# A change to a kernel

A Trainium2 kernel in Tile. Each change is traced through the code before it is run; then its result is given, and at the end why.

## The inputs

From the reference program:

~~~python
D_MODEL = 1024
BATCH = 1
SEQ = 512
DEPTH = 2
MIX_WIDTH = D_MODEL
POOL_WIDTH = MIX_WIDTH // 2
POOL_WINDOWS = (2, 4, 8, 16)
POOL_GROUPS = len(POOL_WINDOWS)
POOL_GC = POOL_WIDTH // POOL_GROUPS
N_HEADS = 4
QK_NOPE = 128
QK_ROPE = 64
V_HEAD = 128
QK_HEAD = QK_NOPE + QK_ROPE
MLA_WIDTH = N_HEADS * V_HEAD
Q_LORA = 384
KV_LORA = 256
ROPE_THETA = 10000.0
SOFTMAX_SCALE = 1.0 / math.sqrt(QK_HEAD)
Q_BLOCK = 128
IN_COLS = POOL_WIDTH + Q_LORA + KV_LORA + QK_ROPE
D_FF = 2816
N_SUBLAYERS = 3
EPS = 1e-6
kernel_name = "hybrid_macaron_pool_mla_adaln"
_drawn_inputs = setup_inputs
def setup_inputs(seed: int = 0) -> dict:
    key = jax.random.key(seed)
    ks = jax.random.split(key, 24)
    f32 = jnp.float32
    nrm = lambda k, shape, s: (jax.random.normal(k, shape, f32) * s)
    gain = lambda k, shape: 1.0 + 0.05 * jax.random.normal(k, shape, f32)
    D, F, L = D_MODEL, D_FF, DEPTH
    x = jax.random.normal(ks[0], (BATCH, SEQ, D), f32)
    c = jax.random.normal(ks[1], (BATCH, D), f32)
    positions = jnp.broadcast_to(jnp.arange(SEQ, dtype=jnp.int32)[None, :], (BATCH, SEQ))
    return {
        "x": x,
        "c": c,
        "positions": positions,
        "ada_w": nrm(ks[2], (L, D, 3 * N_SUBLAYERS * D), 0.5 * D ** -0.5),
        "ada_b": nrm(ks[3], (L, 3 * N_SUBLAYERS * D), 0.01),
        "ffn1_norm": gain(ks[4], (L, D)),
        "ffn1_w_gate": nrm(ks[5], (L, D, F), D ** -0.5),
        "ffn1_w_up": nrm(ks[6], (L, D, F), D ** -0.5),
        "ffn1_w_down": nrm(ks[7], (L, F, D), F ** -0.5),
        "mix_norm": gain(ks[8], (L, D)),
        "w_in": nrm(ks[9], (L, D, IN_COLS), D ** -0.5),
        "pool_w": nrm(ks[10], (L, POOL_GROUPS, POOL_GC, POOL_GC), POOL_GC ** -0.5),
        "pool_scale": gain(ks[11], (L, POOL_WIDTH)),
        "q_a_norm": gain(ks[12], (L, Q_LORA)),
        "w_q_b": nrm(ks[13], (L, Q_LORA, N_HEADS * QK_HEAD), Q_LORA ** -0.5),
        "kv_a_norm": gain(ks[14], (L, KV_LORA)),
        "w_kv_b": nrm(ks[15], (L, KV_LORA, N_HEADS * (QK_NOPE + V_HEAD)), KV_LORA ** -0.5),
        "w_out": nrm(ks[16], (L, MIX_WIDTH, D), MIX_WIDTH ** -0.5),
        "ffn2_norm": gain(ks[17], (L, D)),
        "ffn2_w_gate": nrm(ks[18], (L, D, F), D ** -0.5),
        "ffn2_w_up": nrm(ks[19], (L, D, F), D ** -0.5),
        "ffn2_w_down": nrm(ks[20], (L, F, D), F ** -0.5),
        "final_norm": gain(ks[21], (D,)),
    }
def setup_inputs(seed=0):
    import zlib
    import numpy as np
    out = dict(_drawn_inputs(seed))
    spreads = {}
    factors = {'ada_b': 4.386,
     'ffn1_norm': 5.458,
     'mix_norm': 4.093,
     'pool_scale': 4.137,
     'q_a_norm': 8.0,
     'kv_a_norm': 8.0,
     'ffn2_norm': 5.238}
    for name, (base, spread) in spreads.items():
        noise = np.random.default_rng([zlib.crc32(name.encode()), seed]).standard_normal(out[name].shape)
        drawn = base * np.exp(spread * noise) if base else spread * noise
        out[name] = __import__('jax').numpy.asarray(drawn.astype(out[name].dtype))
    for name, factor in factors.items():
        out[name] = (out[name] * factor).astype(out[name].dtype)
    return out
~~~

## The kernel

This version passes the check below. Parts that the changes do not touch are left out, as marked.

~~~python
import math
from contextlib import ExitStack
import numpy as np
import concourse.bass as bass
import concourse.tile as tile
from concourse import mybir
from concourse.masks import make_identity
from concourse._compat import with_exitstack
F32 = mybir.dt.float32
F32R = mybir.dt.float32r
BF16 = mybir.dt.bfloat16
I32 = mybir.dt.int32
# ... lines 13 to 15 left out
P = 128
D = 1024
S = 512
L = 2
F = 2816
KD = D // P
NF = F // P
NH = 4
QL = 384
KVL = 256
EPS = 1e-6
SCALE = 1.0 / math.sqrt(192.0)
NEG = -1.0e30
V_ADAB = 0
V_N1 = 72
V_NM = 80
V_N2 = 88
V_QA = 96
V_KVA = 99
V_PS = 101
V_L = 105
V_FIN = 2 * V_L
V_INV = V_FIN + 8
NV = V_INV
PARTS = (7, 7, 8)
# ... lines 41 to 49 stand in the diff
MIX_OFF = {}
_o = 0
for _n, _w in MIX_UNITS:
    MIX_OFF[_n] = (_o, _w)
    _o += _w
MIX_W = _o
@with_exitstack
def trunk(ctx: ExitStack, tc: tile.TileContext, xT, c, pos, vec, cst, ada, wgu, wd, wmix, out):
    nc = tc.nc
# ... lines 59 to 65 stand in the diff
    small = ctx.enter_context(tc.tile_pool(name="small", bufs=4))
    ps = ctx.enter_context(tc.tile_pool(name="ps", bufs=8, space=bass.MemoryType.PSUM))
    uid = [0]
    def nm(s):
        uid[0] += 1
        return f"{s}_{uid[0]}"
    def bank(s="b"):
        return ps.tile([P, S], F32, tag="bank", name=nm(s))
    def atile(s="a", dt=F32R):
        return act.tile([P, S], dt, tag="act", name=nm(s))
    def ttile(s="t"):
        return tmp.tile([P, S], F32, tag="tmp", name=nm(s), bufs=6)
    x = []
    for k in range(KD):
        xt = xp.tile([P, S], F32, name=f"x{k}", tag=f"x{k}")
        nc.sync.dma_start(xt, xT[k * P:(k + 1) * P, :])
        x.append(xt)
    vec_sb = const.tile([P, NV], F32, name="vec_sb")
    nc.sync.dma_start(vec_sb, vec)
    cst_sb = const.tile([P, 2], F32, name="cst_sb")
    nc.sync.dma_start(cst_sb, cst)
    c_sb = const.tile([P, D], F32, name="c_sb")
    nc.sync.dma_start(c_sb, c.to_broadcast([P, D]))
    A.activation(c_sb, c_sb, AF.Silu)
    ident = const.tile([P, P], F32, name="ident")
    make_identity(nc, ident)
    identb = const.tile([P, P], BF16, name="identb")
    V.tensor_copy(identb, ident)
    ones = const.tile([P, P], F32, name="ones")
    V.memset(ones, 1.0)
    negm = const.tile([P, P], F32, name="negm")
    V.memset(negm, 0.0)
    G.affine_select(out=negm, in_=negm, pattern=[[-1, P]], compare_op=ALU.is_ge,
                    fill=NEG, base=0, channel_multiplier=1)
    negb = const.tile([P, P], BF16, name="negb")
    V.tensor_copy(negb, negm)
    cnt_i = const.tile([P, 16], I32, name="cnt_i")
    G.iota(cnt_i, pattern=[[1, 16]], base=1, channel_multiplier=0)
    rcnt = const.tile([P, 16], F32, name="rcnt")
    V.tensor_copy(rcnt, cnt_i)
    V.reciprocal(rcnt, rcnt)
    magic = const.tile([P, 4], I32, name="magic")
    V.memset(magic, 0x5F3759DF + 1)
    sinT = const.tile([P, S], F32, name="sinT")
    cosT = const.tile([P, S], F32, name="cosT")
    def rope_tables():
        pos_i = tmp.tile([P, S], I32, name="pos_i", tag="tmp", bufs=6)
        nc.sync.dma_start(pos_i, pos.to_broadcast([P, S]))
        ang = ttile("ang")
        V.tensor_copy(ang, pos_i)
        V.tensor_scalar(ang, ang, cst_sb[:, 0:1], None, op0=ALU.mult)
        rk = ttile("rk")
        MAGIC = 12582912.0
        V.tensor_scalar(rk, ang, 1.0 / (2.0 * math.pi), MAGIC, op0=ALU.mult, op1=ALU.add)
        V.tensor_scalar(rk, rk, MAGIC, None, op0=ALU.subtract)
        C1 = 6.25
        C2 = 17.0 / 512.0
        C3 = 2.0 * math.pi - C1 - C2
        for cc in (C1, C2, C3):
            V.scalar_tensor_tensor(ang, rk, -cc, ang, op0=ALU.mult, op1=ALU.add)
        PI = 3.1415925
        V.tensor_scalar(ang, ang, PI, -PI, op0=ALU.min, op1=ALU.max)
        A.activation(sinT, ang, AF.Sin)
        V.tensor_scalar(sinT, sinT, cst_sb[:, 1:2], None, op0=ALU.mult)
        V.scalar_tensor_tensor(rk, ang, -1.0, ang, op0=ALU.mult, op1=ALU.max)
        V.tensor_scalar(rk, rk, -1.0, math.pi / 2, op0=ALU.mult, op1=ALU.add)
        A.activation(cosT, rk, AF.Sin)
    raw_mod = {}
    mods = {}
# ... lines 135 to 141 stand in the diff
        dst = rm[j][:, g:g + 1] if g < 8 else rm[2][:, 2 * (g - 8) + j:2 * (g - 8) + j + 1]
        junk = tmp.tile([P, D], BF16, name=nm("junk"), tag="junk", bufs=1)
# ... lines 144 to 150 stand in the diff
        b0 = l * V_L + V_ADAB + s * 24
        vn = l * V_L + (V_N1, V_NM, V_N2)[s]
        a, e = ks.start, ks.stop
        V.tensor_tensor(sh[:, ks], rm[0][:, ks], vec_sb[:, b0 + a:b0 + e], op=ALU.add)
        V.scalar_tensor_tensor(am[:, ks], rm[1][:, ks], 1.0, vec_sb[:, b0 + 8 + a:b0 + 8 + e], op0=ALU.add, op1=ALU.add)
        V.tensor_tensor(am[:, ks], am[:, ks], vec_sb[:, vn + a:vn + e], op=ALU.mult)
    def ada_gate(l, s):
        gt = mod_tiles(l, s)[2]
        b0 = l * V_L + V_ADAB + s * 24
        V.tensor_tensor(gt, raw_mod[(l, s)][2], vec_sb[:, b0 + 16:b0 + 24], op=ALU.add)
        if s != 1:
            V.tensor_scalar(gt, gt, 0.5, None, op0=ALU.mult)
    def ada_step(n=1, fine=False):
        for _ in range(n):
            if not ada_q:
                return
            l, s, g, j = ada_q.pop(0)
            ada_block(l, s, g, j)
            if fine and g < 8 and j == 1:
                ada_ss(l, s, slice(g, g + 1))
            elif (g, j) == (7, 1):
                ada_ss(l, s, slice(0, 8))
            if (g, j) == (11, 1):
                ada_gate(l, s)
# ... lines 175 to 180 stand in the diff
            if s == 1:
                for n, w in MIX_UNITS:
                    units.append((("m", l, n), wmix[l][:, MIX_OFF[n][0]:MIX_OFF[n][0] + w], w))
            else:
                f = 2 * l + (s == 2)
                c0 = 0
                for h, nf in enumerate(PARTS):
                    for cc in range(c0, c0 + nf):
                        for j in range(2):
                            units.append((("gu", f, cc, j), wgu[f, cc, j], 1024))
                    for d in range(KD):
                        units.append((("d", f, h, d), wd[f, d][:, c0 * P:(c0 + nf) * P], nf * P))
                    c0 += nf
    order = {u[0]: i for i, u in enumerate(units)}
    split = {}
    nxt = [0]
    def prep(upto, lo_eng=None):
        while nxt[0] <= min(upto, len(units) - 1):
            key, src, w = units[nxt[0]]
            raw = wp.tile([P, 1024], F32, tag="raw", name=nm("raw"), bufs=4)
            nc.sync.dma_start(raw[:, :w], src)
            hi = wp.tile([P, 1024], F32R, tag="hi", name=nm("hi"), bufs=NW)
            lo = wp.tile([P, 1024], F32R, tag="lo", name=nm("lo"), bufs=NW)
            A.activation(hi[:, :w], raw[:, :w], AF.Copy)
            (lo_eng or V).tensor_tensor(lo[:, :w], raw[:, :w], hi[:, :w].bitcast(F32), op=ALU.subtract)
            split[key] = (hi, lo)
            nxt[0] += 1
# ... lines 208 to 227 stand in the diff
        V.tensor_tensor(y.bitcast(I32), y.bitcast(I32), magic[:, :w], op=ALU.add)
        q = small.tile([P, 4], F32, name=nm("vq"), tag="vq")[:, :w]
        for _ in range(3):
            V.tensor_tensor(q, y, y, op=ALU.mult)
# ... lines 232 to 242 stand in the diff
        dg = ttile("dg")[:, :nb * P]
# ... lines 244 to 256 stand in the diff
                return
# ... lines 258 to 275 stand in the diff
            A.activation(hi[:, ts], o, AF.Copy)
            V.tensor_tensor(lo[:, ts], o, hi[:, ts].bitcast(F32), op=ALU.subtract)
        else:
            A.activation(hi[:, ts], o, AF.Copy, scale=sc)
            V.scalar_tensor_tensor(lo[:, ts], o, sc, hi[:, ts].bitcast(F32), op0=ALU.mult, op1=ALU.subtract)
        return hi, lo
# ... lines 282 to 301 stand in the diff
                    hid[cc] = (atile("gh"), atile("gl"))
                hi, lo = hid[cc]
                n = ts.stop - ts.start
                sg = ttile("sg")[:, :n]
                A.activation(sg, og, AF.Silu)
                V.tensor_tensor(sg, sg, ou, op=ALU.mult)
                A.activation(hi[:, ts], sg, AF.Copy)
                V.tensor_tensor(lo[:, ts], sg, hi[:, ts].bitcast(F32), op=ALU.subtract)
            done = 0
            if h == 0:
                ws = [weights(("gu", f, cc, j), 0) for cc in range(n_first) for j in range(2)]
                for ts, os_ in first_group(ws, nrm, token_sets):
                    for cc in range(n_first):
                        evac(cc, os_[2 * cc], os_[2 * cc + 1], ts)
                done = n_first
            for cc in range(c0 + done, c0 + nf):
                wg, wu = weights(("gu", f, cc, 0)), weights(("gu", f, cc, 1))
                og, ou = bank("og"), bank("ou")
# ... lines 320 to 397 stand in the diff
        for b in (0, 64):
            V.tensor_tensor(t2[b:b + 32], o[b + 32:b + 64], sinT[b:b + 32], op=ALU.mult)
# ... lines 400 to 406 stand in the diff
            w = weights(("m", l, key))
            o = bank("oz")
# ... lines 409 to 424 stand in the diff
        V.tensor_tensor(krl, kr, krh.bitcast(F32), op=ALU.subtract)
        diffs = []
# ... lines 427 to 434 stand in the diff
                nx = ttile("pw")
                G.tensor_copy(nx[:, :sh], cur[:, :sh])
# ... lines 437 to 450 stand in the diff
            o = bank("okn")
            mm3([[(o, wk[0][:, k * 512 + h * P:k * 512 + (h + 1) * P], wk[1][:, k * 512 + h * P:k * 512 + (h + 1) * P],
                   kvn[k][0], kvn[k][1])] for k in range(2)])
            kn.append(split_ps(o))
        wv = weights(("m", l, "w_v"))
        vv = []
        for t in range(4):
            o = bank("ov")
            tb = slice(t * P, (t + 1) * P)
# ... lines 460 to 473 stand in the diff
            o = bank("oqr")
            mm3([[(o, w[0][:, k * 256 + u * P:k * 256 + (u + 1) * P], w[1][:, k * 256 + u * P:k * 256 + (u + 1) * P],
                   qn[k][0], qn[k][1])] for k in range(3)])
            r = rope(o)
            a, b = atile("qra"), atile("qrb")
            A.activation(a[0:64], r[0:64], AF.Copy, scale=SCALE)
            A.activation(b[64:128], r[64:128], AF.Copy, scale=SCALE)
# ... lines 481 to 486 stand in the diff
            o = bank("op")
            cs = slice(g * P, (g + 1) * P)
# ... lines 489 to 575 stand in the diff
    return v.reshape(-1, P).T
def kernel(**inputs):
    import concourse.bacc as bacc
    from concourse.bass_utils import run_bass_kernel_spmd
    a = {k: np.asarray(v) for k, v in inputs.items()}
    cc = np.ascontiguousarray
    xT = cc(a["x"][0].T)
    aw = a["ada_w"].reshape(L, D, 3, 3, 8, P)
    ss = aw[:, :, :, 0:2].transpose(0, 2, 4, 3, 5, 1)
    gg = aw[:, :, :, 2].reshape(L, D, 3, 4, 2, P).transpose(0, 2, 3, 4, 5, 1)
    ada = cc(np.concatenate([ss, gg], axis=2))
    vcols = []
    for l in range(L):
        vcols += [_cols(a["ada_b"][l]), _cols(a["ffn1_norm"][l]), _cols(a["mix_norm"][l]), _cols(a["ffn2_norm"][l]),
                  _cols(a["q_a_norm"][l]), _cols(a["kv_a_norm"][l]), _cols(a["pool_scale"][l])]
    vcols.append(_cols(a["final_norm"]))
    vec = cc(np.concatenate(vcols, axis=1))
    p = np.arange(P)
    cst = cc(np.stack([_inv_freq()[p % 32], np.where(p % 64 < 32, -1.0, 1.0).astype(np.float32)], axis=1))
    wgu, wd = [], []
    for l in range(L):
        for n in ("ffn1", "ffn2"):
            g = a[f"{n}_w_gate"][l].reshape(KD, P, NF, P)
            u = a[f"{n}_w_up"][l].reshape(KD, P, NF, P)
            wgu.append(np.stack([g, u]).transpose(3, 0, 2, 1, 4).reshape(NF, 2, P, 1024))
            d = a[f"{n}_w_down"][l].reshape(NF, P, KD, P)
            wd.append(d.transpose(2, 1, 0, 3).reshape(KD, P, NF * P))
    wgu, wd = cc(np.stack(wgu)), cc(np.stack(wd))
    wmix = []
    for l in range(L):
        wi = a["w_in"][l].reshape(KD, P, -1)
        def blk(cols):
            return wi[:, :, cols].transpose(1, 0, 2).reshape(P, KD * P)
# ... lines 609 to 615 left out
        for j in range(4):
            b[f"p_in{j}"] = blk(j * P + r(P))
        wk = a["w_kv_b"][l].reshape(2, P, NH, 2, P).transpose(3, 1, 0, 2, 4).reshape(2, P, 1024)
        b["w_k"], b["w_v"] = wk[0], wk[1]
        wq = a["w_q_b"][l].reshape(3, P, NH, 192).transpose(1, 0, 2, 3)
        b["w_qn0"] = wq[:, :, 0:2, :128].reshape(P, 768)
        b["w_qn1"] = wq[:, :, 2:4, :128].reshape(P, 768)
        b["w_qr"] = wq[..., 128:].reshape(P, 768)
        b["w_pool"] = a["pool_w"][l].transpose(1, 0, 2).reshape(P, 512)
        wo = a["w_out"][l].reshape(2, 4, P, 4, 256).transpose(0, 3, 2, 1, 4).reshape(2, 4, P, 1024)
        for u in range(4):
            b[f"wo_p{u}"], b[f"wo_a{u}"] = wo[0, u], wo[1, u]
        wmix.append(np.concatenate([b[n] for n, _ in MIX_UNITS], axis=1))
    wmix = cc(np.stack(wmix))
    arrays = {"xT": xT, "c": cc(a["c"]), "pos": cc(a["positions"]), "vec": vec, "cst": cst, "ada": ada,
              "wgu": wgu, "wd": wd, "wmix": wmix}
    nc = bacc.Bacc("TRN2", target_bir_lowering=False, num_devices=1)
    args = [nc.dram_tensor(f"in_{n}", v.shape, mybir.dt.from_np(v.dtype), kind="ExternalInput").ap()
            for n, v in arrays.items()]
    out = nc.dram_tensor("out_0", (D, S), F32, kind="ExternalOutput").ap()
    with tile.TileContext(nc) as tc:
        trunk(tc, *args, out)
    r = run_bass_kernel_spmd(nc, [{f"in_{n}": v for n, v in arrays.items()}], core_ids=[0])
    return np.ascontiguousarray(r.results[0]["out_0"].T).reshape(1, S, D)
~~~

## The check

Each version is built for the chip and then run in the instruction-level simulator with its race detector on. The run must end, and the outputs must be finite and agree with the reference within bounds. A version can fail by a data race, a semaphore race, a deadlock, NaN or inf, wrong values, a read of memory that it has not written, or a refusal by the build. The simulator fills memory that was never written with NaN and refuses most reads of bytes that still belong to an earlier tile. Tile gives a tile its slot at its first write; tiles of one tag take their slots in the order in which the code first writes them, while other ready work may be reordered; a deadlock over slots is found when the kernel is built.

## Change 1, to the kernel above

~~~diff
--- before.py
+++ after.py
@@ -41,9 +41,10 @@
 NW = 7
 AHEAD = 4
 NSW = 3
+NXA = 4
 MIX_UNITS = (
     [(n, 1024) for n in ("kv_in0", "kv_in1", "q_in0", "q_in1", "q_in2", "kr_in", "p_in0", "p_in1", "p_in2", "p_in3", "w_k", "w_v")]
-    + [("w_qn0", 768), ("w_qn1", 768), ("w_qr", 768), ("w_pool", 512)]
+    + [("w_qr", 768), ("w_qn0", 768), ("w_qn1", 768), ("w_pool", 512)]
     + [(f"wo_p{u}", 1024) for u in range(4)]
     + [(f"wo_a{u}", 1024) for u in range(4)]
 )
@@ -59,7 +60,7 @@
     V, A, G, T = nc.vector, nc.scalar, nc.gpsimd, nc.tensor
     const = ctx.enter_context(tc.tile_pool(name="const", bufs=1))
     xp = ctx.enter_context(tc.tile_pool(name="xp", bufs=1))
-    act = ctx.enter_context(tc.tile_pool(name="act", bufs=39))
+    act = ctx.enter_context(tc.tile_pool(name="act", bufs=37))
     wp = ctx.enter_context(tc.tile_pool(name="wp", bufs=2))
     adap = ctx.enter_context(tc.tile_pool(name="adap", bufs=2))
     tmp = ctx.enter_context(tc.tile_pool(name="tmp", bufs=2))
@@ -135,7 +136,7 @@
     ada_q = [(l, s, g, j) for l in range(L) for s in range(3) for g in range(12) for j in range(2)]
     def ada_block(l, s, g, j):
         if (l, s) not in raw_mod:
-            raw_mod[(l, s)] = [small.tile([P, 8], F32, name=nm("rmod"), tag=f"rmod{i}", bufs=2) for i in range(3)]
+            raw_mod[(l, s)] = [small.tile([P, 8], F32, name=nm("rmod"), tag=f"rmod{i}", bufs=3) for i in range(3)]
         rm = raw_mod[(l, s)]
         w = adap.tile([P, D], F32, tag="ada", name=nm("ada"), bufs=3)
         nc.sync.dma_start(w, ada[l, s, g, j])
@@ -144,7 +145,7 @@
         V.scalar_tensor_tensor(junk, w, 1.0, c_sb, op0=ALU.mult, op1=ALU.mult, accum_out=dst)
     def mod_tiles(l, s):
         if (l, s) not in mods:
-            mods[(l, s)] = [small.tile([P, 8], F32, name=nm("mod"), tag=f"mod{i}", bufs=2) for i in range(3)]
+            mods[(l, s)] = [small.tile([P, 8], F32, name=nm("mod"), tag=f"mod{i}", bufs=3) for i in range(3)]
         return mods[(l, s)]
     def ada_ss(l, s, ks):
         rm, (sh, am, _) = raw_mod[(l, s)], mod_tiles(l, s)
@@ -175,6 +176,22 @@
     def ada_until(l, s, g):
         while ada_q and ada_q[0] <= (l, s, g, 1):
             ada_step()
+    clock = [0.0]
+    hooks = []
+    def later(us, fn):
+        hooks.append((clock[0] + us, len(hooks), fn))
+    def tick():
+        while hooks:
+            h = min(hooks, key=lambda e: e[:2])
+            if h[0] > clock[0]:
+                return
+            hooks.remove(h)
+            h[2]()
+    def mm(o, w, m, start, stop):
+        n = m.shape[-1]
+        per = 4 if w.dtype == F32 or (w.dtype == F32R and n < 256) else 1
+        clock[0] += per * (n / 2400.0 + 0.0025)
+        T.matmul(o, w, m, start=start, stop=stop)
     units = []
     for l in range(L):
         for s in range(3):
@@ -208,20 +225,22 @@
     def weights(key, ahead=AHEAD):
         prep(order[key] + ahead)
         return split.pop(key)
-    def mm_hi(items, k, first):
-        for o, wh, wl, ah, al in items:
-            T.matmul(o, wh, ah, start=first, stop=False)
-        for o, wh, wl, ah, al in items:
-            T.matmul(o, wl, ah, start=False, stop=False)
-    def mm_lo(items, last):
-        for o, wh, wl, ah, al in items:
-            T.matmul(o, wh, al, start=False, stop=last)
-    def mm3(blocks):
+    def mm3(blocks, before_hi=None, before_lo=None):
         n = len(blocks)
-        for k in range(n):
-            mm_hi(blocks[k], k, k == 0)
-        for k in range(n):
-            mm_lo(blocks[k], k == n - 1)
+        for k, items in enumerate(blocks):
+            if before_hi:
+                before_hi(k)
+            for o, wh, wl, ah, al in items:
+                mm(o, wh, ah, k == 0, False)
+            for o, wh, wl, ah, al in items:
+                mm(o, wl, ah, False, False)
+            tick()
+        for k, items in enumerate(blocks):
+            if before_lo:
+                before_lo(k)
+            for o, wh, wl, ah, al in items:
+                mm(o, wh, al, False, k == n - 1)
+            tick()
     def rsqrt(a, w):
         y = small.tile([P, 4], F32, name=nm("vy"), tag="vy")[:, :w]
         V.tensor_scalar(y.bitcast(I32), a.bitcast(I32), 1, -1, op0=ALU.logical_shift_right, op1=ALU.bitwise_xor)
@@ -232,11 +251,11 @@
             V.scalar_tensor_tensor(q, q, -0.5, a, op0=ALU.mult, op1=ALU.mult)
             V.scalar_tensor_tensor(y, q, 1.5, y, op0=ALU.add, op1=ALU.mult)
         return y
-    def rms_rows(acc, n, t0, t1):
-        nb = (t1 - t0) // P
+    def rms_diag(acc, n, ts):
+        nb = (ts.stop - ts.start) // P
         st = bank("st")
         for i in range(nb):
-            T.matmul(st[:, i * P:(i + 1) * P], acc[:, t0 + i * P:t0 + (i + 1) * P], ones, start=True, stop=True)
+            mm(st[:, i * P:(i + 1) * P], acc[:, ts.start + i * P:ts.start + (i + 1) * P], ones, True, True)
         a = small.tile([P, 4], F32, name=nm("va"), tag="va")[:, :nb]
         V.tensor_scalar(a, st.rearrange("p (i j) -> p i j", j=P)[:, :nb, 0], 1.0 / n, EPS, op0=ALU.mult, op1=ALU.add)
         y = rsqrt(a, nb)
@@ -244,13 +263,17 @@
         V.tensor_tensor(dg.rearrange("p (i j) -> p i j", j=P),
                         ident.unsqueeze(1).to_broadcast([P, nb, P]),
                         y.unsqueeze(2).to_broadcast([P, nb, P]), op=ALU.mult)
-        rb = bank("rb")[:, :nb * P]
-        T.matmul(rb, ones, dg, start=True, stop=True)
+        return dg
+    def rms_rows(dg):
+        rb = bank("rb")[:, :dg.shape[-1]]
+        mm(rb, ones, dg, True, True)
         return rb
     class Norm:
-        def __init__(self):
+        def __init__(self, l, s):
+            self.l, self.s = l, s
             self.acc = tmp.tile([P, S], F32, tag="acc", name=nm("acc"), bufs=1)
             self.hh = self.hl = None
+            self.todo = {}
         def square(self, d, ts, eng):
             if d == 0:
                 A.activation(self.acc[:, ts], x[0][:, ts], AF.Square)
@@ -258,18 +281,53 @@
             sq = ttile("sq")
             A.activation(sq[:, ts], x[d][:, ts], AF.Square)
             eng.tensor_tensor(self.acc[:, ts], self.acc[:, ts], sq[:, ts], op=ALU.add)
-        def rows(self, ts):
-            return rms_rows(self.acc, D, ts.start, ts.stop)
-        def alloc(self):
-            self.hh = [atile("hh") for _ in range(KD)]
-            self.hl = [atile("hl") for _ in range(KD)]
-        def modulate(self, l, s, ts, rb, k):
-            sh, am, _ = mods[(l, s)]
-            xa = ttile("xa")[:, ts]
-            V.scalar_tensor_tensor(xa, x[k][:, ts], am[:, k:k + 1], rb, op0=ALU.mult, op1=ALU.mult)
-            A.activation(self.hh[k][:, ts], xa, AF.Identity, bias=sh[:, k:k + 1])
-            V.scalar_tensor_tensor(self.hl[k][:, ts], xa, sh[:, k:k + 1], self.hh[k][:, ts].bitcast(F32),
-                                   op0=ALU.add, op1=ALU.subtract)
+        def do(self, ts, what):
+            steps = self.todo[ts.start]
+            if what not in steps:
+                return
+            while steps:
+                name = next(iter(steps))
+                steps.pop(name)()
+                if name == what:
+                    return
+        def start(self, ts, delays=(1.9, 3.3, 0.3, 0.5, 4.7, 0.45)):
+            d_st, d_rb, d_x, x_k, d_lo, lo_k = delays
+            steps = self.todo[ts.start] = {}
+            got = {}
+            def st():
+                got["dg"] = rms_diag(self.acc, D, ts)
+                later(d_rb, lambda: self.do(ts, "rb"))
+            def rb():
+                got["rb"] = rms_rows(got["dg"])
+                if self.hh is None:
+                    self.hh = [atile("hh") for _ in range(KD)]
+                    self.hl = [atile("hl") for _ in range(KD)]
+                for k in range(KD):
+                    later(d_x + x_k * k, lambda k=k: self.do(ts, ("hi", k)))
+                for k in range(KD):
+                    later(d_lo + lo_k * k, lambda k=k: self.do(ts, ("lo", k)))
+            def hi(k):
+                sh, am, _ = mods[(self.l, self.s)]
+                if ts is ALL:
+                    xa = got[k] = atile("xa", F32)
+                else:
+                    xa = got[k] = tmp.tile([P, 256], F32, tag="xa", name=nm("xa"), bufs=NXA)
+                V.scalar_tensor_tensor(xa, x[k][:, ts], am[:, k:k + 1], got["rb"], op0=ALU.mult, op1=ALU.mult)
+                A.activation(self.hh[k][:, ts], xa, AF.Identity, bias=sh[:, k:k + 1])
+            def lo(k):
+                sh = mods[(self.l, self.s)][0]
+                V.scalar_tensor_tensor(self.hl[k][:, ts], got[k], sh[:, k:k + 1], self.hh[k][:, ts].bitcast(F32),
+                                       op0=ALU.add, op1=ALU.subtract)
+            steps["st"] = st
+            steps["rb"] = rb
+            for k in range(KD):
+                steps[("hi", k)] = lambda k=k: hi(k)
+                if k >= NXA - 1 and ("lo", k - NXA + 1) not in steps:
+                    steps[("lo", k - NXA + 1)] = lambda k=k: lo(k - NXA + 1)
+            for k in range(KD):
+                if ("lo", k) not in steps:
+                    steps[("lo", k)] = lambda k=k: lo(k)
+            later(d_st, lambda: self.do(ts, "st"))
     def split_ps(o, ts=slice(0, S), sc=None, into=None):
         hi, lo = into if into is not None else (atile("sh"), atile("sl"))
         if sc is None:
@@ -282,20 +340,25 @@
     ALL = slice(0, S)
     HALVES = [slice(0, 256), slice(256, S)]
     def first_group(ws, nrm, token_sets):
-        outs = []
         for ts in token_sets:
             n = ts.stop - ts.start
             os_ = [bank("fg")[:, :n] for _ in ws]
+            nrm.do(ts, "rb")
             blocks = [[(o, w[0][:, k * P:(k + 1) * P], w[1][:, k * P:(k + 1) * P], nrm.hh[k][:, ts], nrm.hl[k][:, ts])
                        for o, w in zip(os_, ws)] for k in range(KD)]
-            mm3(blocks)
-            outs.append(os_)
+            mm3(blocks, lambda k: nrm.do(ts, ("hi", k)), lambda k: nrm.do(ts, ("lo", k)))
             yield ts, os_
-    def ffn(l, s, nrm, token_sets, n_first, last):
+    def finish(nx, downs):
+        for ts in HALVES:
+            for d, product, add in downs:
+                o = product(ts)
+                add(o, ts)
+                nx.square(d, ts, V)
+            nx.start(ts)
+    def ffn(l, s, nrm, token_sets, n_first, steps, end):
         f = 2 * l + (s == 2)
         c0 = 0
         for h, nf in enumerate(PARTS):
-            gh = [atile("gh") for _ in range(0)]
             hid = {}
             def evac(cc, og, ou, ts):
                 if cc not in hid:
@@ -320,78 +383,86 @@
                 mm3([[(o, w[0][:, k * P:(k + 1) * P], w[1][:, k * P:(k + 1) * P], nrm.hh[k], nrm.hl[k])
                       for o, w in ((og, wg), (ou, wu))] for k in range(KD)])
                 evac(cc, og, ou, ALL)
-                ada_step()
+                ada_step(steps)
             if h == 0:
                 ada_until(l, s, 11)
                 if l == 0 and s == 0:
                     rope_tables()
             gt = mods[(l, s)][2]
-            def down(d, w, ts):
-                n = ts.stop - ts.start
-                o = bank("od")[:, :n]
+            def product(d, w, ts):
+                o = bank("od")[:, :ts.stop - ts.start]
                 mm3([[(o, w[0][:, i * P:(i + 1) * P], w[1][:, i * P:(i + 1) * P],
                        hid[c0 + i][0][:, ts], hid[c0 + i][1][:, ts])] for i in range(nf)])
+                return o
+            def add(d, o, ts):
                 V.scalar_tensor_tensor(x[d][:, ts], o, gt[:, d:d + 1], x[d][:, ts], op0=ALU.mult, op1=ALU.add)
             if h + 1 < len(PARTS):
                 for d in range(KD):
-                    down(d, weights(("d", f, h, d)), ALL)
+                    add(d, product(d, weights(("d", f, h, d)), ALL), ALL)
                     if d % 2:
                         ada_step()
             else:
-                nx = Norm()
+                nx = Norm(*end) if end else Final()
                 for d in range(KD - NSW):
-                    down(d, weights(("d", f, h, d)), ALL)
+                    add(d, product(d, weights(("d", f, h, d)), ALL), ALL)
                     nx.square(d, ALL, G)
                     if d % 2:
                         ada_step()
+                if end:
+                    ada_until(*end, 7)
                 ws = {d: weights(("d", f, h, d), 0) for d in range(KD - NSW, KD)}
                 prep(order[("d", f, h, KD - 1)] + 4)
-                last(nx, [lambda ts, d=d: down(d, ws[d], ts) for d in range(KD - NSW, KD)], range(KD - NSW, KD))
+                finish(nx, [(d, lambda ts, d=d: product(d, ws[d], ts), lambda o, ts, d=d: add(d, o, ts))
+                            for d in range(KD - NSW, KD)])
             c0 += nf
-    def boundary(l, s):
-        def run(nx, downs, ds):
-            ada_until(l, s, 7)
-            res = []
-            for ts in HALVES:
-                for dn, d in zip(downs, ds):
-                    dn(ts)
-                    nx.square(d, ts, V)
-                rb = nx.rows(ts)
-                if nx.hh is None:
-                    nx.alloc()
+        return nx
+    class Final(Norm):
+        def __init__(self):
+            super().__init__(L, 0)
+        def start(self, ts):
+            steps = self.todo[ts.start] = {}
+            got = {}
+            def st():
+                got["dg"] = rms_diag(self.acc, D, ts)
+                later(3.3, lambda: self.do(ts, "rb"))
+            def rb():
+                rbank = rms_rows(got["dg"])
                 for k in range(KD):
-                    nx.modulate(l, s, ts, rb, k)
-            state["nrm"] = nx
-        return run
-    def final(nx, downs, ds):
-        for ts in HALVES:
-            for dn, d in zip(downs, ds):
-                dn(ts)
-                nx.square(d, ts, V)
-            rb = nx.rows(ts)
-            for k in range(KD):
-                o = ttile("fo")[:, ts]
-                V.scalar_tensor_tensor(o, x[k][:, ts], vec_sb[:, V_FIN + k:V_FIN + k + 1], rb, op0=ALU.mult, op1=ALU.mult)
-                nc.sync.dma_start(out[k * P:(k + 1) * P, ts], o)
-    state = {}
-    def norm_split(raw, n, vcol):
-        acc = ttile("acs")
-        A.activation(acc, raw[0], AF.Square)
-        for r in raw[1:]:
-            sq = ttile("sq")
-            A.activation(sq, r, AF.Square)
-            V.tensor_tensor(acc, acc, sq, op=ALU.add)
-        rb = rms_rows(acc, n, 0, S)
-        outs = []
-        for i, r in enumerate(raw):
-            xr = ttile("xr")
-            V.tensor_tensor(xr, r, rb, op=ALU.mult)
-            hi, lo = atile("nh"), atile("nl")
-            g = vec_sb[:, vcol + i:vcol + i + 1]
-            A.activation(hi, xr, AF.Copy, scale=g)
-            V.scalar_tensor_tensor(lo, xr, g, hi.bitcast(F32), op0=ALU.mult, op1=ALU.subtract)
-            outs.append((hi, lo))
-        return outs
+                    o = ttile("fo")[:, ts]
+                    V.scalar_tensor_tensor(o, x[k][:, ts], vec_sb[:, V_FIN + k:V_FIN + k + 1], rbank,
+                                           op0=ALU.mult, op1=ALU.mult)
+                    nc.sync.dma_start(out[k * P:(k + 1) * P, ts], o)
+            steps["st"], steps["rb"] = st, rb
+            later(1.9, lambda: self.do(ts, "st"))
+    class SubNorm:
+        def __init__(self, raw, n, vcol, delays=(2.5, 3.7, 0.5)):
+            self.raw, self.n, self.vcol = raw, n, vcol
+            self.out = []
+            acc = self.acc = tmp.tile([P, S], F32, tag="acc", name=nm("acs"), bufs=1)
+            A.activation(acc, raw[0], AF.Square)
+            for r in raw[1:]:
+                sq = ttile("sq")
+                A.activation(sq, r, AF.Square)
+                V.tensor_tensor(acc, acc, sq, op=ALU.add)
+            self.steps = [self.st, self.rb]
+            self.d_rb = delays[1]
+            later(delays[0], lambda: self.do(1))
+        def do(self, n):
+            while len(self.steps) > 2 - n:
+                self.steps.pop(0)()
+        def st(self):
+            self.dg = rms_diag(self.acc, self.n, ALL)
+            later(self.d_rb, lambda: self.do(2))
+        def rb(self):
+            rb = rms_rows(self.dg)
+            for i, r in enumerate(self.raw):
+                xr = ttile("xr")
+                V.tensor_tensor(xr, r, rb, op=ALU.mult)
+                hi, lo = atile("nh"), atile("nl")
+                g = vec_sb[:, self.vcol + i:self.vcol + i + 1]
+                A.activation(hi, xr, AF.Copy, scale=g)
+                V.scalar_tensor_tensor(lo, xr, g, hi.bitcast(F32), op0=ALU.mult, op1=ALU.subtract)
+                self.out.append((hi, lo))
     def rope(o):
         t1, t2 = ttile("r1"), ttile("r2")
         V.tensor_tensor(t1, o, cosT, op=ALU.mult)
@@ -400,7 +471,7 @@
             V.tensor_tensor(t2[b + 32:b + 64], o[b:b + 32], sinT[b + 32:b + 64], op=ALU.mult)
         G.tensor_tensor(t1, t1, t2, op=ALU.add)
         return t1
-    def mixer(l, nrm, last):
+    def mixer(l, nrm, end):
         vb = l * V_L
         hh, hl = nrm.hh, nrm.hl
         def proj(key):
@@ -409,16 +480,19 @@
             mm3([[(o, w[0][:, k * P:(k + 1) * P], w[1][:, k * P:(k + 1) * P], hh[k], hl[k])] for k in range(KD)])
             return o
         ws = [weights(("m", l, n), 0) for n in ("kv_in0", "kv_in1", "q_in0", "q_in1")]
+        hh = None
         zs = [atile("z", F32) for _ in ws]
         for ts, os_ in first_group(ws, nrm, HALVES):
             for z, o in zip(zs, os_):
                 V.tensor_copy(z[:, ts], o)
+        hh, hl = nrm.hh, nrm.hl
         ckv, cq = zs[:2], zs[2:]
-        kvn = norm_split(ckv, KVL, vb + V_KVA)
+        kvn_ = SubNorm(ckv, KVL, vb + V_KVA)
         z = atile("z", F32)
         V.tensor_copy(z, proj("q_in2"))
         cq.append(z)
-        qn = norm_split(cq, QL, vb + V_QA)
+        kvn_.do(2)
+        qn_ = SubNorm(cq, QL, vb + V_QA)
         kr = rope(proj("kr_in"))
         krh, krl = atile("krh"), atile("krl")
         A.activation(krh, kr, AF.Copy)
@@ -427,8 +501,7 @@
         for g in range(4):
             win = 2 << g
             z = atile("z", F32)
-            o = proj(f"p_in{g}")
-            A.activation(z, o, AF.Copy)
+            A.activation(z, proj(f"p_in{g}"), AF.Copy)
             cur = z
             sh = 1
             while sh < win:
@@ -437,14 +510,19 @@
                 G.tensor_tensor(nx[:, sh:], cur[:, sh:], cur[:, :S - sh], op=ALU.add)
                 cur = nx
                 sh *= 2
-            df = ttile("df")
-            V.tensor_tensor(df[:, :win], cur[:, :win], rcnt[:, :win], op=ALU.mult)
-            V.tensor_tensor(df[:, :win], df[:, :win], z[:, :win], op=ALU.subtract)
-            V.scalar_tensor_tensor(df[:, win:], cur[:, win:], 1.0 / win, z[:, win:], op0=ALU.mult, op1=ALU.subtract)
-            hi, lo = atile("dh"), atile("dl")
-            A.activation(hi, df, AF.Copy)
-            V.tensor_tensor(lo, df, hi.bitcast(F32), op=ALU.subtract)
-            diffs.append((hi, lo))
+            def pool_end(g=g, win=win, z=z, cur=cur):
+                df = ttile("df")
+                V.tensor_tensor(df[:, :win], cur[:, :win], rcnt[:, :win], op=ALU.mult)
+                V.tensor_tensor(df[:, :win], df[:, :win], z[:, :win], op=ALU.subtract)
+                V.scalar_tensor_tensor(df[:, win:], cur[:, win:], 1.0 / win, z[:, win:], op0=ALU.mult, op1=ALU.subtract)
+                hi, lo = atile("dh"), atile("dl")
+                A.activation(hi, df, AF.Copy)
+                V.tensor_tensor(lo, df, hi.bitcast(F32), op=ALU.subtract)
+                diffs.append((hi, lo))
+            later(2.0 + 2.0 * (g + 1), pool_end)
+        kvn_.do(2)
+        qn_.do(2)
+        kvn, qn = kvn_.out, qn_.out
         wk = weights(("m", l, "w_k"))
         kn = []
         for h in range(NH):
@@ -460,14 +538,6 @@
             mm3([[(o, kvn[k][0][:, tb], kvn[k][1][:, tb], wv[0][:, k * 512:(k + 1) * 512], wv[1][:, k * 512:(k + 1) * 512])]
                  for k in range(2)])
             vv.append(split_ps(o))
-        qh = []
-        for u in range(2):
-            w = weights(("m", l, f"w_qn{u}"))
-            for hh_ in range(2):
-                o = bank("oqn")
-                mm3([[(o, w[0][:, k * 256 + hh_ * P:k * 256 + (hh_ + 1) * P], w[1][:, k * 256 + hh_ * P:k * 256 + (hh_ + 1) * P],
-                       qn[k][0], qn[k][1])] for k in range(3)])
-                qh.append(split_ps(o, sc=SCALE))
         w = weights(("m", l, "w_qr"))
         qr = []
         for u in range(2):
@@ -481,6 +551,18 @@
             V.scalar_tensor_tensor(a[64:128], r[0:64], SCALE, a[0:64].bitcast(F32), op0=ALU.mult, op1=ALU.subtract)
             V.scalar_tensor_tensor(b[0:64], r[64:128], SCALE, b[64:128].bitcast(F32), op0=ALU.mult, op1=ALU.subtract)
             qr += [a, b]
+        qh = []
+        for u in range(2):
+            w = weights(("m", l, f"w_qn{u}"))
+            for hh_ in range(2):
+                o = bank("oqn")
+                mm3([[(o, w[0][:, k * 256 + hh_ * P:k * 256 + (hh_ + 1) * P], w[1][:, k * 256 + hh_ * P:k * 256 + (hh_ + 1) * P],
+                       qn[k][0], qn[k][1])] for k in range(3)])
+                qh.append(split_ps(o, sc=SCALE))
+        while len(diffs) < 4:
+            h = min(hooks, key=lambda e: e[:2])
+            hooks.remove(h)
+            h[2]()
         w = weights(("m", l, "w_pool"))
         yp = []
         for g in range(4):
@@ -489,87 +571,140 @@
             mm3([[(o, w[0][:, cs], w[1][:, cs], diffs[g][0], diffs[g][1])]])
             yp.append(split_ps(o, sc=vec_sb[:, vb + V_PS + g:vb + V_PS + g + 1]))
         gt = mods[(l, 1)][2]
-        def out_block(w, dd, d, ys, ts):
-            n = ts.stop - ts.start
-            o = bank("oo")[:, :n]
-            mm3([[(o, w[0][:, k * 256 + dd * P:k * 256 + (dd + 1) * P], w[1][:, k * 256 + dd * P:k * 256 + (dd + 1) * P],
+        def product(w, d, ys, ts):
+            o = bank("oo")[:, :ts.stop - ts.start]
+            c = (d % 2) * P
+            mm3([[(o, w[0][:, k * 256 + c:k * 256 + c + P], w[1][:, k * 256 + c:k * 256 + c + P],
                    ys[k][0][:, ts], ys[k][1][:, ts])] for k in range(4)])
+            return o
+        def add(d, o, ts):
             V.scalar_tensor_tensor(x[d][:, ts], o, gt[:, d:d + 1], x[d][:, ts], op0=ALU.mult, op1=ALU.add)
-        def scores(h):
-            pa, pb, pc = atile("pa", F32), atile("pb", F32), atile("pc", F32)
-            pn = [pa[:, 0:P], pb[:, 0:256], pa[:, P:], pc]
-            for i in range(4):
+        jobs = [(half, h) for half in range(2) for h in range(NH)]
+        probs, pts = {}, {}
+        ya = [(atile("yh"), atile("yl")) for _ in range(0)]
+        def scores(job):
+            half, h = job
+            p = wp.tile([P, 1024], F32, tag="raw", name=nm("p"), bufs=4)
+            sm = small.tile([P, 2], F32, name=nm("sm"), tag="sm", bufs=4)
+            parts = []
+            c = 0
+            for i in (2 * half, 2 * half + 1):
                 n = (i + 1) * P
                 nn = max(n, 256)
                 qs = slice(i * P, (i + 1) * P)
                 o = bank("os")
-                T.matmul(o[:, :nn], qh[h][0][:, qs], kn[h][0][:, :nn], start=True, stop=False)
-                T.matmul(o[:, :nn], qh[h][1][:, qs], kn[h][0][:, :nn], start=False, stop=False)
-                T.matmul(o[:, :nn], qh[h][0][:, qs], kn[h][1][:, :nn], start=False, stop=False)
-                T.matmul(o[:, :nn], qr[h][:, qs], krh[:, :nn], start=False, stop=False)
-                T.matmul(o[:, :nn], qr[h][:, qs], krl[:, :nn], start=False, stop=False)
-                T.matmul(o[:, qs], identb, negb, start=False, stop=True)
+                mm(o[:, :nn], qh[h][0][:, qs], kn[h][0][:, :nn], True, False)
+                mm(o[:, :nn], qh[h][1][:, qs], kn[h][0][:, :nn], False, False)
+                mm(o[:, :nn], qh[h][0][:, qs], kn[h][1][:, :nn], False, False)
+                mm(o[:, :nn], qr[h][:, qs], krh[:, :nn], False, False)
+                mm(o[:, :nn], qr[h][:, qs], krl[:, :nn], False, False)
+                mm(o[:, qs], identb, negb, False, True)
                 m = small.tile([P, 1], F32, name=nm("m"), tag="m", bufs=8)
                 V.tensor_reduce(m, o[:, :n], axis=AX.X, op=ALU.max, negate=True)
-                p = pn[i]
-                sm = small.tile([P, 1], F32, name=nm("sm"), tag="sm", bufs=8)
-                A.activation(p, o[:, :n], AF.Exp, bias=m, accum_out=sm)
-                V.reciprocal(sm, sm)
-                G.tensor_scalar(p, p, sm, None, op0=ALU.mult)
-            return pn
-        def attend(h, pn):
-            b0, b1, b2 = bank("t0"), bank("t1"), bank("t2")
-            dst = [b0, b1[:, :384], b2[:, :256], b1[:, 384:]]
-            for i in range(4):
-                for j in range(i + 1):
-                    T.transpose(dst[j][:, (i - j) * P:(i - j + 1) * P], pn[i][:, j * P:(j + 1) * P], ident)
-            s0, s1 = split_ps(b0), split_ps(b1)
-            s2 = (atile("s2h"), atile("s2l"))
-            for z in s2:
-                G.memset(z[:, 256:384].bitcast(F32), 0.0)
-            split_ps(b2[:, :256], slice(0, 256), into=s2)
-            for z, src in zip(s2, s1):
-                G.tensor_copy(z[:, 384:], src[:, 384:].bitcast(F32))
-            o = bank("opv")
+                pp = p[:, c:c + n]
+                A.activation(pp, o[:, :n], AF.Exp, bias=m, accum_out=sm[:, i % 2:i % 2 + 1])
+                parts.append(pp)
+                c += n
+                tick()
+            V.reciprocal(sm, sm)
+            for i in range(2):
+                G.tensor_scalar(parts[i], parts[i], sm[:, i:i + 1], None, op0=ALU.mult)
+            probs[job] = parts
+        def transposes(job):
+            half, h = job
+            parts = probs.pop(job)
+            hi = wp.tile([P, 1024], F32R, tag="hi", name=nm("pth"), bufs=NW)
+            lo = wp.tile([P, 1024], F32R, tag="lo", name=nm("ptl"), bufs=NW)
+            for z in (hi, lo):
+                G.memset(z[:, 0:P].bitcast(F32), 0.0)
+            nj = 2 * half + 2
+            last = nj - 1
+            b0 = bank("t0")
+            def tr(dst, i, j):
+                clock[0] += 0.22
+                T.transpose(dst, parts[i][:, j * P:(j + 1) * P], ident)
+            tr(b0[:, P:2 * P], 1, last)
+            tr(b0[:, 2 * P:3 * P], 0, 0)
+            tr(b0[:, 3 * P:], 1, 0)
+            split_ps(b0[:, P:], slice(P, 512), into=(hi, lo))
+            if half:
+                b1 = bank("t1")
+                for j in (1, 2):
+                    for i in range(2):
+                        tr(b1[:, ((j - 1) * 2 + i) * P:((j - 1) * 2 + i + 1) * P], i, j)
+                split_ps(b1, slice(512, 1024), into=(hi, lo))
+            tick()
+            pts[job] = (hi, lo)
+        def values(job):
+            half, h = job
+            hi, lo = pts.pop(job)
+            if half == 0:
+                ya.append((atile("yh"), atile("yl")))
+            o = bank("opv")[:, :256]
             cs = slice(h * P, (h + 1) * P)
-            rhs = [s0, [t[:, :384] for t in s1], [t[:, :256] for t in s2], [t[:, 256:] for t in s2]]
-            q0 = [0, P, 2 * P, 2 * P]
-            for j in range(4):
+            nj = 2 * half + 2
+            for n, j in enumerate([*range(nj)]):
+                c = 0 if j == nj - 1 else 256 * (j + 1)
                 vh, vl = vv[j][0][:, cs], vv[j][1][:, cs]
-                T.matmul(o[:, q0[j]:], vh, rhs[j][0], start=(j == 0), stop=False)
-                T.matmul(o[:, q0[j]:], vl, rhs[j][0], start=False, stop=False)
-                T.matmul(o[:, q0[j]:], vh, rhs[j][1], start=False, stop=(j == 3))
-            return split_ps(o)
-        ya = []
-        pns = [scores(0)]
-        for u in range(4):
-            w = weights(("m", l, f"wo_p{u}"))
-            for dd in range(2):
-                out_block(w, dd, 2 * u + dd, yp, ALL)
-        for h in range(NH):
-            if h + 1 < NH:
-                pns.append(scores(h + 1))
-            ya.append(attend(h, pns[h]))
-            ada_step()
-        ws = [weights(("m", l, f"wo_a{u}"), 0) for u in range(4)]
+                mm(o, vh, hi[:, c:c + 256], n == 0, False)
+                mm(o, vl, hi[:, c:c + 256], False, False)
+                mm(o, vh, lo[:, c:c + 256], False, n == nj - 1)
+            tick()
+            split_ps(o, HALVES[half], into=ya[h])
+        def pooled(ds):
+            for d in ds:
+                if d % 2 == 0:
+                    pooled.w = weights(("m", l, f"wo_p{d // 2}"))
+                add(d, product(pooled.w, d, yp, ALL), ALL)
+        nx = Norm(*end)
+        pooled(range(0, 6))
+        woa = {}
+        def out_a(ds, ts):
+            for d in ds:
+                if d // 2 not in woa:
+                    woa[d // 2] = weights(("m", l, f"wo_a{d // 2}"), 0)
+                add(d, product(woa[d // 2], d, ya, ts), ts)
+                nx.square(d, ts, V)
+        n = len(jobs)
+        for i in range(n + 2):
+            if i < n:
+                scores(jobs[i])
+            if i in (0, 1):
+                pooled([6 + i])
+            if i == 6:
+                out_a([0, 1, 2], HALVES[0])
+            if i == 7:
+                out_a([3, 4, 5], HALVES[0])
+            if 0 <= i - 1 < n:
+                transposes(jobs[i - 1])
+            if i == 8:
+                out_a([6, 7], HALVES[0])
+                nx.start(HALVES[0])
+            if 0 <= i - 2 < n:
+                values(jobs[i - 2])
+        out_a(range(KD), HALVES[1])
+        nx.start(HALVES[1])
         prep(order[("m", l, "wo_a3")] + 3)
-        last(Norm(), [lambda ts, d=d: out_block(ws[d // 2], d % 2, d, ya, ts) for d in range(KD)], range(KD))
-    nrm = Norm()
-    nrm.alloc()
+        return nx
+    nrm = Norm(0, 0)
     for d in range(KD):
         nrm.square(d, ALL, G)
-    rb = nrm.rows(ALL)
+    nrm.start(ALL)
+    prep(1, G)
     for k in range(KD):
-        if k < 6:
-            prep(k, G)
         ada_step(2, fine=True)
-        nrm.modulate(0, 0, ALL, rb, k)
+        if k in (1, 3):
+            prep(k + 2, G)
+    nrm.do(ALL, "rb")
     for l in range(L):
-        ffn(l, 0, nrm, [ALL] if l == 0 else HALVES, 3 if l == 0 else 2, boundary(l, 1))
+        nrm = ffn(l, 0, nrm, [ALL] if l == 0 else HALVES, 3 if l == 0 else 2, 2, (l, 1))
         ada_until(l, 1, 11)
-        mixer(l, state["nrm"], boundary(l, 2))
-        ffn(l, 2, state["nrm"], HALVES, 2, boundary(l + 1, 0) if l + 1 < L else final)
-        nrm = state["nrm"]
+        nrm = mixer(l, nrm, (l, 2))
+        nrm = ffn(l, 2, nrm, HALVES, 2, 1, (l + 1, 0) if l + 1 < L else None)
+    while hooks:
+        h = min(hooks, key=lambda e: e[:2])
+        hooks.remove(h)
+        h[2]()
 def _inv_freq():
     return (1.0 / (np.float32(10000.0) ** (np.arange(0, 64, 2, dtype=np.float32) / np.float32(64)))).astype(np.float32)
 def _cols(v):
~~~

### Trace

1. The hunks, in order.
- `NXA = 4`; `w_qr` moves ahead of `w_qn0/1` in `MIX_UNITS`.
- Pool `act` 39→37 slots; tags `rmod*`, `mod*` 2→3.
- New `clock`, `hooks`, `later`, `tick`, `mm`: trace-time deferral of code.
- `mm3` gains callbacks and `tick()`.
- `rms_rows` splits into `rms_diag` (bank `st`, tmp tile `dg`) and `rms_rows` (bank `rb`).
- `Norm` gets `start/do`; `xa` goes to tag `act` (ALL) or new tag `xa`, 4 slots.
- `first_group`, `finish`, `ffn`, `Final`, `SubNorm` (accumulator moves to tag `acc`, 1 slot).
- Mixer: deferred `pool_end` (tag `tmp`, 6 slots), `qh` after `qr`, attention as 8 jobs (`p` on tag `raw`, 4 slots; `pth/ptl` on `hi/lo`, 7 slots), `out_a` holding `woa`.
- New prologue and final hook drain.

2. Norm steps. The order is st, rb, hi0, hi1, hi2, hi3, lo0, hi4, lo1, … Within one half, `xa` k=4 reuses the slot of k=0, and lo0 is traced before it. `do` runs earlier steps first. `blocks` needs only `nrm.hh` and `nrm.hl`, set by `nrm.do(ts, "rb")` one line above. `mods[(l, s)]` exists: `ada_until(*end, 7)` in `ffn`; for the mixer's `Norm(l, 2)`, the s=0 FFN makes 19 or 20 `ada_step(2)` calls plus 10 single steps. For l=0: 16 + 38 + 10 = 64, which is the last of the 64 entries through (0,2,7,1). `ada_ss(0,2)` is therefore traced before the mixer. For l=1: FFN2 of layer 0 ends at entry 72+16 = 88 or later (64 + 20 + 10 = 94), then +50 = 144, the whole queue. Closed.

3. Two halves on tag `xa`. In `finish`, half 1's three down products cost 3×24×0.109 = 7.8 µs. Half 0 has st at 1.9, rb at 5.2, hi k at 5.5+0.5k, so hi0..hi4 and lo0 are traced by 7.8. `first_group` on half 0 forces the rest: six blocks... with 4 items a hi block costs 8×0.109 = 0.87, so the hi pass ends at 14.8. Half 1's rb is due at about 13.0–13.9, its hi0 right after. At that point half 0 holds xa4..xa7 or fewer; half 0's lo k is due at 9.9+0.45k, so lo7 at about 13.1, earlier than half 1's hi0 (≥13.3). `tick` takes the smallest time first, so the slots are released in trace order. In the mixer, `out_a(range(KD), HALVES[1])` gives 8×12×0.109 = 10.5 µs of lead, more margin still. Closed.

4. Tag `acc`, one slot. `kvn_` writes `acc` after `first_group`, which forced both halves' "st". `kvn_.do(2)` precedes `SubNorm(cq…)`. The mixer's `nx.acc` is first written in `out_a`, after `qn_.do(2)`. Each owner's last read precedes the next first write.

5. Tag `tmp` under deferred `pool_end`. A `proj` costs 24×0.216 = 5.2 µs, with 16 ticks. Take time 0 at `SubNorm(cq…)`: sq, sq; st at 2.5 writes `dg`; `rope` at 5.2 writes r1, r2; `krh`, `krl` read r1 at once; rb at 6.2 reads `dg`, writes three `xr`, each consumed at once. g=0 at 10.4: one `pw`; `pool_end` at 14.4. g=1 at 15.6: two `pw`; end at 21.6. g=2 at 20.7: three `pw`, with g=1's last live: at most 3 live. End of g=2 at 28.7. g=3 at 25.9: four `pw`, g=2's last live; peak 3. End of g=3 at 35.9. `df` adds one. Nothing long-lived exceeds 6, and `diffs` is appended in order 14.4, 21.6, 28.7, 35.9, so `diffs[g]` matches g.

6. Tag `act`, 37 slots, in the mixer. At the end of `proj("p_in3")`: hh, hl 16; kvn 4; qn 6; krh, krl 2; diffs 0,1: 4; z of g=2,3: 2. Total 34. After hh/hl die: 12 + 8 diffs + kn 8 + vv 8 = 36 with z3 and kvn still live at the last `vv` writes: z3 dies at 35.9; kn runs 4×1.3 to 31.1, vv to 36.3. At the last `vv` split kvn is already dead: 8 + 8 + 16 = 32. Then qr 4 → 36. Then qh: head 0 adds 2 with qn still needed by heads 1..3. Count: qn 6, kr 2, diffs 8, kn 8, vv 8, qr 4 = 36; qh[0] makes 38.

7. Is any of the 36 free at that point? `diffs` is read only by the `w_pool` matmuls, traced after the `qh` loop. `kn`, `krh/krl`, `qr`, `vv` are read in attention. `qn` is read by all four `oqn` groups. The question is whether the matmuls can run ahead. `mm3` for heads 0..3 needs PSUM banks, weights `w_qn0`, `w_qn1`, not `act` slots. Four `oqn` banks can stand unevacuated among 8. Once TensorE finishes head 3, qn's 6 slots free. So qh[0].lo stalls on VectorE until then; do those matmuls need VectorE work placed later? `weights("w_qn1")` was split by `prep` four units ahead. The banks' earlier tenants are evacuated earlier in the trace. So that stall resolves: 30 + 8 = 38 with all of qh, one over 37.

8. The last slot. kr 2 + diffs 8 + kn 8 + vv 8 + qr 4 + qh 8 = 38. The passing code held the same set (qr and qh both before `w_pool`) with 39 slots. qh[3].lo needs a release: the `op` matmuls for g=0 read `diffs[0]` and need only a bank and `w_pool`, so they free 2 slots, giving 36 with qh complete. `yp[g]` then takes 2 while `diffs[g+1]` frees 2 by matmul alone; all four `op` groups can run ahead. After them: 30 + yp 8 = 38 again. `yp[3].lo` needs a release. `yp[0]` is last read in `pooled([7])`; every `pooled` product reads `ys[3][1]`, so none completes. The passing code ran `scores(0)` with 3 further tiles, so its count relied on run-ahead there: 38 + 3 = 41 against 39, relieved by qh[0] dying after `scores(0)` and yp after `wo_p`.

9. Can anything else release a slot? Now qh[h], kn[h], qr[h] are read by both halves: job (1,0) is i=4, the first last-use. To reach it TensorE must run jobs 0..4's scores, ahead of `pooled(range(0, 6))`, which is traced first. Each job takes 2 banks, evacuated by reduce and Exp into `p` on `raw`. Five `p` tiles need 4 slots, so `transposes(job0)` must run; it writes `pth` on tag `hi`. Tiles of one tag are first written in code order. Before `pth` come the prefetches from `pooled`: `wo_p0` through `wo_p3` pull units up to `wo_a3`, which with `wo_p0..3` makes 8 `hi` tiles on 7 slots. `wo_a3`'s `hi` needs `wo_p0` released, whose products need `yp[3].lo`. The matmuls of (1,0) could go ahead without their `p`, but banks follow tag order: the six `oo` banks come first and can be started (hi pass), holding 6 of 8; `pooled([6])`, `pooled([7])` take the last two before job 2's banks. Job 4's `os` banks then have no slot. Cycle: `yp[3].lo` → act slot → job 4 scores → bank → `oo` completion → `yp[3].lo`.

10. The remaining places. `scores`: widths 128+256 and 384+512 ≤ 1024. `values`: half 0 reads columns 256:512 (j=0) and 0:256 (j=1), written by the memset of 0:128 and the split into 128:512; half 1 adds 512:1024 from `b1`. All written. GpSimd touches only SBUF. The lines printed agree with the count of 38: krh, krl, 8 kn, 8 vv, 4 qr, 8 qh, 8 yp.

11. Weighing. No unwritten read or illegal operand was found. The live set on tag `act` reaches 38 at `yp[3]` against 37 slots, and the only release lies behind eight banks that cannot finish. That holds on every schedule, and slot deadlocks are found at build. The forecast is a deadlock in the first mixer.

Verdict before the run: it deadlocks (chance of passing: 7 in 100).

### Result

The version deadlocked.

~~~text
DeadlockException: Deadlock detected!
Tile mod_1616_8550 (needed by I-8862, InstTensorTensor from kernel.py::161) is waiting for a slot of tag 'mod2' of pool 'small' (bufs=3); all of that tag's slots are held by mod_1269_6576, mod_319_1589, mod_524_2687.
Tile mod_1811_9577 (needed by I-9580, InstTensorScalarPtr from kernel.py::156) is waiting for a slot of tag 'mod1' of pool 'small' (bufs=3); all of that tag's slots are held by mod_1268_6575, mod_1615_8549, mod_523_2686.
Tile mod_1810_9576 (needed by I-9579, InstTensorTensor from kernel.py::155) is waiting for a slot of tag 'mod0' of pool 'small' (bufs=3); all of that tag's slots are held by mod_1267_6574, mod_1614_8548, mod_522_2685.
Tile sl_781_3896 (needed by I-3898, InstTensorScalarPtr from kernel.py::338) is waiting for a slot of tag 'act' of pool 'act' (bufs=37); all of that tag's slots are held by krh_652_3421, krl_653_3422, qra_742_3763, qra_747_3787, qrb_743_3764, qrb_748_3788, sh_704_3636, sh_707_3647, sh_713_3666, sh_716_3677, sh_722_3694, sh_725_3705, sh_728_3716, sh_734_3735, sh_753_3809, sh_756_3823, sh_762_3843, sh_765_3857, sh_771_3871, sh_774_3879, sh_777_3887, sh_780_3895, sl_705_3637, sl_708_3648, sl_714_3667, sl_717_3678, sl_723_3695, sl_726_3706, sl_729_3717, sl_735_3736, sl_754_3810, sl_757_3824, sl_76 [cut]
Tile hi_805_4029 (needed by I-4031, InstActivation from kernel.py::221) is waiting for a slot of tag 'hi' of pool 'wp' (bufs=7); all of that tag's slots are held by hi_737_3741, hi_750_3795, hi_759_3829, hi_768_3863, hi_784_3902, hi_789_3936, hi_794_3970.
Tile os_810_4049 (needed by I-4050, InstMatmult from kernel.py::194) is waiting for a slot of tag 'bank' of pool 'ps' (bufs=8); all of that tag's slots are held by oo_786_3906, oo_787_3920, oo_791_3940, oo_792_3954, oo_796_3974, oo_797_3988, oo_807_4033, op_779_3891.
If the tiles on a line above must be live at the same time, raise bufs= for their tag or give some of them another tag.
[cut]
~~~

## Trying a fix

Steps 8 and 9 found it: `sl_781_3896`, the low half of `yp[3]`, is the 38th live tile on the 37 slots of `act` (holder list cut), and `os_810_4049` finds eight banks held. One place outside `act` is needed; tag `acc` is idle until `out_a`.

~~~diff
--- before.py
+++ after.py
@@ -570,5 +570,7 @@
             cs = slice(g * P, (g + 1) * P)
             mm3([[(o, w[0][:, cs], w[1][:, cs], diffs[g][0], diffs[g][1])]])
-            yp.append(split_ps(o, sc=vec_sb[:, vb + V_PS + g:vb + V_PS + g + 1]))
+            yph = atile("yph")
+            ypl = tmp.tile([P, S], F32R, tag="acc", name=nm("ypl"), bufs=1) if g == 3 else atile("ypl")
+            yp.append(split_ps(o, sc=vec_sb[:, vb + V_PS + g:vb + V_PS + g + 1], into=(yph, ypl)))
         gt = mods[(l, 1)][2]
         def product(w, d, ys, ts):
~~~

With seven `yp` tiles in `act` the set is 30 + 7 = 37, at no extra space. `acc` passes from `qn_`, whose reads are traced, to `ypl`, then to `nx.acc`, first written at `i == 6` after `pooled([7])`. The `ya` tiles start at `i == 2`, after all reads of `yp`, and reach 34 before job 4 frees five. The `mod` waits look like run-ahead. Later layers and the norms' deferred steps remain unrun, the main risk. Chance of passing: 80 in 100.

The patched version passed the check.

The run confirms that 37 `act` places suffice once `yp[3][1]` lies in `acc`; a chip was not used. The patch cures the fault and keeps the cut to 37 and all reordering. It adds an order: `nx.acc` cannot be written before the `pooled` products have read `ypl`. Nothing is spare at `yp[3]`. The `mod` waits went with the stall, as the forecast expected, and later layers passed too.

## Why change 1 failed

The deciding rule comes from the check: a tile needs a free slot at its first write, and tiles of one tag are first written in code order. A shortage of one is fatal only when no holder can reach its last read. Here every `pooled` product reads `ys[3][1]`, and the scores that would free `qh[0]`, `kn[0]` and `qr[0]` lie behind banks that those products and the last `op` hold. Before the change, `bufs=39` covered the same 38 tiles.

On a chip. The build stops while the instructions are being ordered, so no program exists and nothing reaches a chip.

The trace in hindsight. Step 8 decided it, with 38 tiles against 37 at `yp[3].lo`. The result also confirms step 9's eight `hi` tiles on seven slots.

False steps:
- Step 9, "`pooled([6])`, `pooled([7])` take the last two before job 2's banks": the bank `op` still to be read for `yp[3].lo` is one of the eight and `pooled([6])` takes the eighth, so job 1's first `os` bank is already blocked.
- Step 2, "64 + 20 + 10 = 94": `ada_until(l, s, 11)` lifts 69 to 72, giving 97; the conclusion stands.
- Step 3, "rb at 5.2": the two fp32 `st` matmuls add 0.45 first, giving at least 5.65. The fp32 `rb` matmul adds 0.44 more, so the later times of that step are early too: hi k is due at 6.4+0.5k and lo k at 10.8+0.45k at the earliest, and half 1's products end at about 8.7, not 7.8. The hi pass has eight blocks, not "six blocks". Half 0's lo7 still precedes half 1's hi0.
- Step 5, "rb at 6.2": four `st` matmuls add 0.89, giving at least 7.09. They also move "`rope` at 5.2" to about 6.1, and with the 0.86 of the `rb` matmul "g=0 at 10.4" becomes about 12.1; the later times shift alike and their order stands.
- Step 6, "36 with z3 and kvn still live at the last `vv` writes": z3 is last read by the `pool_end` that writes `diffs[3]`, so it is dead once `diffs` counts 8, and kvn is last read by the matmuls before the last `vv` split. The 32 given next stands.

To carry over. When a change lowers a tag's `bufs`, adds tiles to the tag or moves last reads later, count the tag's live tiles at each first write. At any overshoot, check whether the releasing reads can still get every slot that they and the work before them need, PSUM banks included, counting the bank that the stalled write has yet to read.
